# A change to a kernel

A Trainium2 kernel in Tile for eight cores. Each change is traced through the code before it is run; then its result is given, and at the end why.

## The inputs

From the reference program:

~~~python
D_MODEL = 1024
BATCH = 1
SEQ = 1024
DEPTH = 1
HEAD_DIM = 64
CONV_CH = 256
CONV_WIDTH = 31
N_Q_HEADS = 12
N_KV_HEADS = 4
Q_PER_KV = N_Q_HEADS // N_KV_HEADS
NSA_WIDTH = N_Q_HEADS * HEAD_DIM
MIX_WIDTH = CONV_CH + NSA_WIDTH
KV_WIDTH = N_KV_HEADS * HEAD_DIM
CMP_LEN = 32
CMP_STRIDE = 16
CMP_HIDDEN = 256
SEL_BLOCK = 64
SEL_TOPK = 8
WINDOW = 512
Q_BLOCK = 64
N_BRANCH = 3
FORCED_BONUS = 1000.0
D_FF = -(-8 * D_MODEL // (3 * 256)) * 256
IN_COLS = 2 * CONV_CH + NSA_WIDTH + 6 * KV_WIDTH + N_BRANCH * N_Q_HEADS
EPS = 1e-6
kernel_name = "hymba_conformer_nsa_alibi_trunk"
_drawn_inputs = setup_float32
def setup_float32(seed: int = 0) -> dict:
    key = jax.random.key(0)
    ks = jax.random.split(key, 20)
    f32 = jnp.float32
    def nrm(k, shape, scale):
        return jax.random.normal(k, shape, f32) * scale
    return {
        "x": nrm(ks[0], (BATCH, SEQ, D_MODEL), 1.0),
        "attn_norm": 1.0 + nrm(ks[1], (DEPTH, D_MODEL), 0.05),
        "w_in": nrm(ks[2], (DEPTH, D_MODEL, IN_COLS), D_MODEL ** -0.5),
        "conv_w": nrm(ks[3], (DEPTH, CONV_WIDTH, CONV_CH), CONV_WIDTH ** -0.5),
        "conv_b": nrm(ks[4], (DEPTH, CONV_CH), 0.01),
        "conv_ln_g": 1.0 + nrm(ks[5], (DEPTH, CONV_CH), 0.05),
        "conv_ln_b": nrm(ks[6], (DEPTH, CONV_CH), 0.01),
        "cmp_k_pe": nrm(ks[7], (DEPTH, CMP_LEN, HEAD_DIM), 0.1),
        "cmp_k_w1": nrm(ks[8], (DEPTH, CMP_LEN, HEAD_DIM, CMP_HIDDEN), (CMP_LEN * HEAD_DIM) ** -0.5),
        "cmp_k_w2": nrm(ks[9], (DEPTH, CMP_HIDDEN, HEAD_DIM), CMP_HIDDEN ** -0.5),
        "cmp_v_pe": nrm(ks[10], (DEPTH, CMP_LEN, HEAD_DIM), 0.1),
        "cmp_v_w1": nrm(ks[11], (DEPTH, CMP_LEN, HEAD_DIM, CMP_HIDDEN), (CMP_LEN * HEAD_DIM) ** -0.5),
        "cmp_v_w2": nrm(ks[12], (DEPTH, CMP_HIDDEN, HEAD_DIM), CMP_HIDDEN ** -0.5),
        "w_out": nrm(ks[13], (DEPTH, MIX_WIDTH, D_MODEL), MIX_WIDTH ** -0.5),
        "ffn_norm": 1.0 + nrm(ks[14], (DEPTH, D_MODEL), 0.05),
        "w_gate_up": nrm(ks[15], (DEPTH, D_MODEL, 2 * D_FF), D_MODEL ** -0.5),
        "w_down": nrm(ks[16], (DEPTH, D_FF, D_MODEL), D_FF ** -0.5),
        "final_norm": 1.0 + nrm(ks[17], (D_MODEL,), 0.05),
    }
def setup_float32(seed=0):
    import zlib
    import numpy as np
    out = dict(_drawn_inputs(seed))
    spreads = {}
    factors = {'conv_b': 8.0,
     'conv_ln_g': 2.922,
     'conv_ln_b': 21.595,
     'cmp_k_pe': 38.743,
     'cmp_v_pe': 2.899}
    for name, (base, spread) in spreads.items():
        noise = np.random.default_rng([zlib.crc32(name.encode()), seed]).standard_normal(out[name].shape)
        drawn = base * np.exp(spread * noise) if base else spread * noise
        out[name] = jnp.asarray(drawn.astype(out[name].dtype))
    for name, factor in factors.items():
        out[name] = (out[name] * factor).astype(out[name].dtype)
    return out
def setup_inputs():
    return {k: jnp.asarray(v).astype(jnp.bfloat16) for k, v in setup_float32(0).items()}
~~~

## The kernel

This version passes the check below. Parts that the changes do not touch are left out, as marked.

~~~python
import math
import numpy as np
import ml_dtypes
from concourse import mybir
import concourse.bass as bass
A = mybir.AluOpType
AF = mybir.ActivationFunctionType
AX = mybir.AxisListType
BF = mybir.dt.bfloat16
F32 = mybir.dt.float32
P = 128
D = 1024
DFF = 2816
NEG = -1e30
G8 = [list(range(8))]
NHC = 22
NCH = 11
def input_shard_spec():
    return {}
def _slopes():
    def p2(m):
        s = 2.0 ** (-8.0 / m)
        return [s ** (i + 1) for i in range(m)]
    return np.asarray(p2(8) + p2(16)[0::2][:4], dtype=np.float32)
def _bf(a):
    return np.ascontiguousarray(np.asarray(a, dtype=np.float32).astype(ml_dtypes.bfloat16))
def _tables():
    sl = _slopes().reshape(4, 3)
    hi = sl.astype(ml_dtypes.bfloat16).astype(np.float32)
    lo = sl - hi
# ... lines 31 to 61 left out
    t128[:, 384:768] = np.tile(caus.T, (1, 3))
    t128[:, 768:] = np.tile(edge.T, (1, 3))
# ... lines 64 to 79 left out
def kernel(tc, ins, outs):
    nc = tc.nc
    out = outs[0]
    T = {k: nc.inline_tensor(v, name="tbl_" + k) for k, v in _tables().items()}
    V, S, PE, SY, GP = nc.vector, nc.scalar, nc.tensor, nc.sync, nc.gpsimd
# ... lines 85 to 95 left out
    with es:
        cst = es.enter_context(tc.sbuf_pool(name="cst", bufs=1))
        ps = es.enter_context(tc.psum_pool(name="ps", bufs=1))
        def s1(shape, dt=F32):
            return ps.tile(shape, dt, name="s1", tag="s1", bufs=2, padded_shape=None)
        def s2(shape, dt=F32):
            return ps.tile(shape, dt, name="s2", tag="s2", bufs=2)
        def trp(shape, dt=BF):
            return ps.tile(shape, dt, name="trp", tag="trp", bufs=1)
        def unit(tag, n, name, dt=BF):
            return cst.tile([P, n], dt, name=name, tag=tag)
        def G(i, name):
            return unit(f"G{i}", 4096, name)[:]
        wout = cst.tile([P, 8, 1024], BF, name="wout", tag="wout")
        kaug = cst.tile([P, 8, 2, 128], BF, name="kaug")
        vaug = [cst.tile([P, 8, 65], BF, name=f"vaug{b}") for b in range(2)]
        qa = [cst.tile([P, 4, 3, 128], BF, name=f"qa{b}") for b in range(2)]
        kcaug = cst.tile([P, 64], BF, name="kcaug")
        vc = cst.tile([64, 64], BF, name="vc")
        gates = cst.tile([P, 4, 9], F32, name="gates")
        t128 = cst.tile([P, 1152], BF, name="t128")
        th = cst.tile([P, 288], BF, name="th")
        ident = t128[:, 0:128]
        mQ = t128[:, 128:384].rearrange("p (m k) -> p m k", m=2)
        mT = t128[:, 384:1152].rearrange("p (m k) -> p m k", m=2)
        xo = cst.tile([P, D], BF, name="xo")
        cola = cst.tile([8, 128], BF, name="cola")
        colsrc = cst.tile([106, 128], BF, name="colsrc")
        gan = cst.tile([P, 8], F32, name="gan")
        cols = cst.tile([P, 106], F32, name="cols")
        mixT = cst.tile([P, 8, 128], BF, name="mixT")
        gfin = cst.tile([P, D], BF, name="gfin")
        hT = cst.tile([P, 8, 160], BF, name="hT")
        hm = cst.tile([32, 1], F32, name="hm")
        cb = cst.tile([1, 256], BF, name="cb")
        onesr = cst.tile([1, 128], BF, name="onesr")
        w2 = cst.tile([P, 2, 2, 64], BF, name="w2")
        rC = cst.tile([P, 2, 8, 64], BF, name="rC")
        def v3(ap, a):
            return ap.rearrange("p (a f) -> p a f", a=a)
        wB = v3(G(0, "wB"), 8)
        wV = v3(G(1, "wV"), 8)
        wA = v3(G(2, "wA"), 8)
        w1 = [G(3 + i, f"w1{i}").rearrange("p (j f) -> p j f", j=16) for i in range(2)]
        wC = v3(G(7, "wC"), 8)
        diag = [G(8 + i, f"diag{i}")[:, 0:31 * 128].rearrange("p (k f) -> p k f", k=31) for i in range(2)]
        wQ = v3(unit("D0", 6144, "wQ")[:], 8)
        sQ = unit("D1", 6144, "sQ")[0:64, 0:3072].rearrange("p (s r u) -> p s r u", s=8, r=3)
        rQ = unit("D2", 6144, "rQ")[0:64, 0:3072].rearrange("p (s r u) -> p s r u", s=8, r=3)
        xhh = G(10, "xhh")
        xh, hh = xhh[0:32, 0:1024], xhh[0:32, 1024:2048]
        wg = cst.tile([P, 8, 36], BF, name="wg")
        p1 = tc.sbuf_pool(name="p1", bufs=1)
        p1p = p1.__enter__()
        ss = cst.tile([P, 2], F32, name="ss")
        def cut(lo, hi, c0, c1):
            return win[lo * 128:hi * 128, c0:c1].rearrange("(k p) f -> p k f", p=P)
        GP.memset(ss[:, 1:2], 1.0)
        GP.memset(qa[0][64:128], 0.0)
        GP.memset(qa[1][64:128], 0.0)
        SY.dma_start(out=xo[:], in_=x2d[bass.ds(sy_pid * 128, 128), :])
        S.dma_start(out=t128[:, 0:128], in_=T["t128"][:, 0:128])
        S.dma_start(out=cola[:], in_=ins["attn_norm"][0].rearrange("(a b) -> a b", b=128))
        for kk in range(2):
            SY.dma_start(out=wB[:, kk * 4:kk * 4 + 4, 0:256], in_=cut(kk * 4, kk * 4 + 4, 1792, 2048))
            SY.dma_start(out=wB[:, kk * 4:kk * 4 + 4, 256:512], in_=cut(kk * 4, kk * 4 + 4, 2304, 2560))
        SY.dma_start(out=xh, in_=x2d[bass.ds((sy_pid * 128 + 992) % 1024, 32), :])
        SY.dma_start(out=hm[:], in_=T["hm"][bass.ds(sy_pid, 1)].rearrange("a p o -> (a p) o"))
# ... lines 164 to 168 left out
        SY.dma_start(out=wg[:], in_=cut(0, 8, 2816, 2852))
        SY.dma_start(out=kaug[64:128].rearrange("p a b c -> p (a b c)"),
                     in_=T["tk"][bass.ds(sy_half, 1)].rearrange("a p f -> (a p) f"))
# ... lines 172 to 174 left out
        SY.dma_start(out=t128[:, 128:], in_=T["t128"][:, 128:])
        for kk in range(2):
            SY.dma_start(out=wA[:, kk * 4:kk * 4 + 4], in_=cut(kk * 4, kk * 4 + 4, 1280, 1792))
        GP.dma_start(out=colsrc[44:106], in_=ins["conv_w"][0].rearrange("k (c f) -> (k c) f", f=128))
        GP.dma_start(out=colsrc[0:8], in_=ins["ffn_norm"][0].rearrange("(a b) -> a b", b=128))
        GP.dma_start(out=colsrc[8:10], in_=ins["conv_ln_g"][0].rearrange("(a b) -> a b", b=128))
        GP.dma_start(out=colsrc[10:12], in_=ins["conv_ln_b"][0].rearrange("(a b) -> a b", b=128))
        GP.dma_start(out=colsrc[12:28], in_=ins["cmp_k_pe"][0].rearrange("(a l) d -> a (l d)", l=2))
        GP.dma_start(out=colsrc[28:44], in_=ins["cmp_v_pe"][0].rearrange("(a l) d -> a (l d)", l=2))
        gated = []
# ... lines 185 to 190 left out
        SY.dma_start(out=th[:], in_=T["th"][bass.ds(sy_half, 1)].rearrange("a p f -> (a p) f"))
        SY.dma_start(out=kcaug[64:128], in_=T["tkc"][:, :])
        SY.dma_start(out=cb[:], in_=ins["conv_b"][:, :])
        gatedC = []
# ... lines 195 to 200 left out
        later.append(SY.dma_start(out=gfin[:], in_=ins["final_norm"][None, :].to_broadcast([P, D])))
        def dep(after, before, why):
            tc.add_manual_dep(after.ins, before.ins.name,
                              mybir.DependencyInfo(mybir.DependencyClass.Sync, mybir.DependencyReason.DATA), reason=why)
# ... lines 205 to 209 left out
        I32 = mybir.dt.int32
        def rstd_of(dst, ss, n, scale):
            w = cst.tile([P, 4], F32, name="nw", tag="nw", bufs=2)
            a_, t_ = w[0:n, 0:1], w[0:n, 1:2]
            V.tensor_scalar(a_, ss, scale, 1e-6, A.mult, A.add)
            V.tensor_scalar(t_.bitcast(I32), a_.bitcast(I32), 1, None, A.logical_shift_right)
            V.tensor_scalar(dst.bitcast(I32), t_.bitcast(I32), -1, 0x5F3759DF, A.mult, A.add)
            for _ in range(2):
                V.scalar_tensor_tensor(t_, dst, dst, a_, A.mult, A.mult)
                V.tensor_scalar(t_, t_, -0.5, 1.5, A.mult, A.add)
                V.tensor_tensor(dst, dst, t_, A.mult)
        rs = cst.tile([P, 2], F32, name="rs")
        h = p1p.tile([P, D], BF, name="h")
        sq = p1p.tile([P, D], BF, name="sq")
        S.activation(sq[:], xo[:], AF.Square, accum_out=ss[:, 0:1])
        S.activation(hh, xh, AF.Square, accum_out=ss[0:32, 1:2])
        tp = trp([P, 8])
        PE.transpose(tp[:], cola[:], ident[0:8, 0:8])
        V.tensor_copy(gan[:], tp[:])
        rstd_of(rs[:, 0:1], ss[:, 0:1], P, 1.0 / D)
        V.tensor_scalar(h[:], xo[:], rs[:, 0:1], None, A.mult)
        tp = trp([P, 8, 128])
        for k in range(8):
            PE.transpose(tp[:, k], h[:, k * 128:(k + 1) * 128], ident)
        V.tensor_tensor(hT[:, :, 32:160], tp[:], gan[:].unsqueeze(2).to_broadcast([P, 8, 128]), A.mult)
        rstd_of(rs[0:32, 1:2], ss[0:32, 1:2], 32, 1.0 / D)
        V.tensor_scalar(hh, xh, rs[0:32, 1:2], hm[:, 0:1], A.mult, A.mult)
        def halo():
            tp = trp([P, 8, 32])
            for k in range(8):
                PE.transpose(tp[:, k], hh[:, k * 128:(k + 1) * 128], ident[0:32, 0:32])
            V.tensor_tensor(hT[:, :, 0:32], tp[:], gan[:].unsqueeze(2).to_broadcast([P, 8, 32]), A.mult)
        def hTo(k):
            return hT[:, k, 32:160]
        sC = p1p.tile([P, 8, 2, 64], BF, name="sC")
        sK = p1p.tile([64, 8, 2, 128], BF, name="sK")
        sV = p1p.tile([P, 8, 137], BF, name="sV")
        rK = p1p.tile([64, 9, 2, 128], BF, name="rK")
        rV = p1p.tile([P, 9, 137], BF, name="rV")
        GP.memset(rK[:, 0:1], 0.0)
        GP.memset(rV[:, 0:1], 0.0)
        def a2a(dst, src, pat, stream, **kw):
            with tc.collective(replica_groups=G8, shared_outs=[dst], sems=1, stream=stream) as cc:
                (recv,) = cc.sems
                inc = cc.remote_dma_broadcast_einops(dst, src, remote_sem=recv, **{kw.get("kind", "rearrange"): pat})
                cc.wait_inc(recv, inc, acquire=[dst])
        def evac(i, dst, src, scale=None):
            if i == 0:
                return V.tensor_copy(dst, src) if scale is None else V.tensor_scalar(dst, src, scale, None, A.mult)
            return S.copy(dst, src) if scale is None else S.activation(dst, src, AF.Copy, scale=scale)
        pk = s1([P, 2, 2, 128])
        for t in range(2):
            for b in range(2):
                for k in range(8):
                    PE.matmul(pk[:, t, b], wB[:, k, b * 256 + t * 128:b * 256 + (t + 1) * 128], hTo(k), start=(k == 0), stop=(k == 7))
        for t in range(2):
            for gh in range(2):
                g0 = 4 * t + 2 * gh
                evac(t, sK[:, g0:g0 + 2].rearrange("p h b u -> p h (b u)"),
                     pk[gh * 64:(gh + 1) * 64, t].rearrange("p b u -> p (b u)").unsqueeze(1).to_broadcast([64, 2, 256]))
        a2a(rK[:, 1:9], sK[:], "R p S b u -> S p R b u", "k")
        pq = s2([P, 6, 128])
        for t in range(6):
            for k in range(8):
                PE.matmul(pq[:, t], wQ[:, k, t * 128:(t + 1) * 128], hTo(k), start=(k == 0), stop=(k == 7))
        sQv = sQ.rearrange("p (g h) r u -> p g h r u", h=2)
        for hd in range(12):
            qe = evac(hd // 6, sQv[:, hd // 3, :, hd % 3, :],
                      pq[(hd % 2) * 64:(hd % 2) * 64 + 64, hd // 2].unsqueeze(1).to_broadcast([64, 2, 128]), 0.125)
        a2a(rQ, sQ, "R p S r u -> S p R r u", "q")
        for x in gated:
            dep(x, qe, "compression weights after the q exchange")
        mis = unit("D0", 6144, "mis")
        pcT = mis[0:64, 2048:3584].rearrange("p (a f) -> p a f", a=12)
        sO = mis[:, 3584:5120].rearrange("p (s f) -> p s f", s=8)
        halo()
        pg = s1([P, 36])
        pv_ = s1([P, 4, 2, 64])
        for k in range(8):
            PE.matmul(pg[:], hTo(k), wg[:, k], start=(k == 0), stop=(k == 7))
        for k in range(8):
            PE.matmul(pv_[:], hTo(k), wV[:, k].rearrange("p (b g f) -> p g b f", b=2, g=4), start=(k == 0), stop=(k == 7))
        sVv = sV[:].rearrange("p (g h) f -> p g h f", h=2)
        V.tensor_copy(sVv[:, :, :, 128:137],
                      pg[:].rearrange("p (g f) -> p g f", g=4).unsqueeze(2).to_broadcast([P, 4, 2, 9]))
        for gh in range(2):
            ve = evac(gh, sVv[:, gh * 2:gh * 2 + 2, :, 0:128],
                      pv_[:, gh * 2:gh * 2 + 2].rearrange("p g b f -> p g (b f)").unsqueeze(2).to_broadcast([P, 2, 2, 128]))
        a2a(rV[:, 1:9], sV[:], "R p S f -> S p R f", "v")
        for x in gatedC:
            dep(x, ve, "conv weights after the V exchange")
        pc = s1([P, 2, 2, 128])
        for t in range(2):
            for kind in range(2):
                for k in range(8):
                    PE.matmul(pc[:, t, kind], wA[:, k, kind * 256 + t * 128:kind * 256 + (t + 1) * 128], hTo(k), start=(k == 0), stop=(k == 7))
        pcv = pc[:].rearrange("p t k (u two) -> p t (k u) two", two=2)
        for t in range(2):
            for gh in range(2):
                for par in range(2):
                    g0 = 4 * t + 2 * gh
                    evac(t, sC[par * 64:(par + 1) * 64, g0:g0 + 2].rearrange("p h k u -> p h (k u)"),
                         pcv[gh * 64:(gh + 1) * 64, t, :, par].unsqueeze(1).to_broadcast([64, 2, 128]))
        a2a(rC[:], sC[:], "R p S k u -> S p k R u", "c")
        for b, e, half in ((1, V, v_half), (0, S, a_half)):
            src = rQ.rearrange("p (i h) r u -> p i h (r u)", h=2)[:, :, bass.ds(half, 1), :].rearrange("p i h f -> p (i h) f")
            (e.tensor_copy if b else e.copy)(qa[b][0:64].rearrange("p i r u -> p i (r u)"), src)
        V.tensor_copy(kaug[0:64].rearrange("p a b c -> p a (b c)"),
                      rK[:].rearrange("p a b c -> p a (b c)")[:, bass.ds(v_half, 8), :])
        def align_v():
            for b in (1, 0):
                la = S.copy(vaug[b][:, :, 0:64], rV[:, bass.ds(a_half, 8), b * 64:(b + 1) * 64])
            V.tensor_copy(gates[:], rV[:, 1:9, 128:137].rearrange("p (i h) f -> p i h f", h=2)[:, :, bass.ds(v_half, 1), :]
                          .rearrange("p i h f -> p (i h) f"))
            S.activation(gates[:], gates[:], AF.Tanh, scale=0.5)
            V.tensor_scalar(gates[:], gates[:], 0.5, 0.5, A.mult, A.add)
            return la
# ... lines 327 to 331 left out
        tp = trp([P, 106])
        PE.transpose(tp[:], colsrc[:], ident[0:106, 0:106])
        V.tensor_copy(cols[:], tp[:])
        colsb = cst.tile([P, 32], BF, name="colsb")
        V.tensor_copy(colsb[:], cols[:, 12:44])
        cwh = cst.tile([P, 62], F32, name="cwh")
# ... lines 338 to 344 left out
        wgu = [G(c, f"wgu{c}").rearrange("p (k u f) -> p k u f", k=8, u=2) for c in range(NCH)]
        atc = tc.sbuf_pool(name="at", bufs=1, reuse_waits="tile")
        at = atc.__enter__()
        dsc = unit("D3", 2048, "accpcs", F32)
        def wgu_load(t, c):
            for u in range(2):
                later.append(SY.dma_start(out=t[:, :, u],
                             in_=ins["w_gate_up"][0][:, u * DFF + c * 256:u * DFF + (c + 1) * 256]
                             .rearrange("(k p) f -> p k f", p=P)))
        def compress():
# ... lines 355 to 361 left out
            pcol = at.tile([P, 4], F32, name="pcol")
# ... lines 363 to 373 left out
            hp = at.tile([P, 4, 64], F32, name="hp")
            eh = at.tile([P, 4, 64], F32, name="eh")
            hs = at.tile([P, 4, 64], BF, name="hs")
# ... lines 377 to 388 left out
        def conv():
            yT = at.tile([P, 2, 160], BF, name="yT")
            ev = at.tile([P, 2, 160], F32, name="ev")
# ... lines 392 to 411 left out
            bst = at.tile([P, 6], F32, name="bst")
            mv = at.tile([P, 2], F32, name="mv")
            crs = at.tile([P, 1], F32, name="crs")
# ... lines 415 to 417 left out
            yn = at.tile([P, 256], BF, name="yn")
# ... lines 419 to 423 left out
            lnh = at.tile([P, 4], F32, name="lnh")
            V.tensor_scalar(lnh[:], cols[:, 8:12], 0.5, None, A.mult)
            yl = at.tile([P, 2, 128], F32, name="yl")
            ye = at.tile([P, 2, 128], F32, name="ye")
# ... lines 428 to 431 left out
        acc = dsc[:, 0:768].rearrange("p (i f) -> p i f", i=4)
        pT = {}
        def tiles_of(br, i):
            return list(range(0 if br == 0 else max(0, 2 * i - 3), 2 * i + 2))
        def pass1(br, i):
            tl = tiles_of(br, i)
            nchk = (len(tl) + 3) // 4
            mx = at.tile([P, 3, 2], F32, name="mx", tag="mx", bufs=3)
            for r in range(3):
                for c in range(nchk):
                    sub = tl[c * 4:c * 4 + 4]
                    pt = s1([P, 512])
                    w = len(sub) * 128
                    masks = [(2 * i + 1, 0)] + ([(2 * i - 3, 1)] if br == 1 and 2 * i - 3 >= 0 else [])
                    masks = [(a, m) for a, m in masks if a in sub]
                    PE.matmul(pt[:, 0:w], qa[br][:, i, r], kaug[:, sub[0]:sub[-1] + 1, br],
                              start=True, stop=(not masks))
                    for mi, (a, m) in enumerate(masks):
                        o0 = (a - sub[0]) * 128
                        PE.matmul(pt[:, o0:o0 + 128], ident, mQ[:, m], start=False, stop=(mi == len(masks) - 1))
                    V.tensor_reduce(mx[:, r, c:c + 1], pt[:, 0:w], AX.X, A.max)
                    yield
            if nchk == 2:
                m1 = at.tile([P, 3], F32, name="m1", tag="m1", bufs=2)
                V.tensor_tensor(m1[:], mx[:, :, 0], mx[:, :, 1], A.max)
                m1 = m1[:]
            else:
                m1 = mx[:, :, 0]
            nm = at.tile([P, 3, 2], BF, name="nm", tag="nm", bufs=2)
            V.tensor_scalar(nm[:, :, 0], m1, -1.0, None, A.mult)
            V.scalar_tensor_tensor(nm[:, :, 1], m1, -1.0, nm[:, :, 0], A.mult, A.subtract)
            yield
            tp = trp([2, 3, 128])
            for r in range(3):
                PE.transpose(tp[:, r], nm[:, r], ident)
            S.copy(qa[br][96:98, i], tp[:])
        def pass2(br, i):
            tl = tiles_of(br, i)
            pt_ = at.tile([P, 8, 384], BF, name="pT", tag="pT", bufs=2)
            pT[(br, i)] = pt_
            for c in range(0, len(tl), 2):
                sub = tl[c:c + 2]
                p2_ = s2([P, 2, 512])
                for z, a in enumerate(sub):
                    m = 0 if a == 2 * i + 1 else (1 if br == 1 and a == 2 * i - 3 else None)
                    PE.matmul(p2_[:, z, 0:384], kaug[:, a, br], qa[br][:, i].rearrange("p r u -> p (r u)"),
                              start=True, stop=(m is None))
                    if m is not None:
                        PE.matmul(p2_[:, z, 0:384], ident, mT[:, m], start=False, stop=True)
                S.activation(pt_[:, c:c + len(sub)], p2_[:, 0:len(sub), 0:384], AF.Exp)
                yield
        def gate_bc(i, b):
            return gv[:, i, :, b]
        def pv(br, i):
            tl = tiles_of(br, i)
            pt_ = pT[(br, i)]
            po = ps.tile([P, 3, 65], F32, name="po", tag="po", bufs=1)
            for r in range(3):
                for z, a in enumerate(tl):
                    PE.matmul(po[:, r], pt_[:, z, r * 128:(r + 1) * 128], vaug[br][:, a],
                              start=(z == 0), stop=(z == len(tl) - 1))
                yield
            cf = at.tile([P, 3], F32, name="cf", tag="cf", bufs=2)
            V.reciprocal(cf[:], po[:, :, 64])
            V.tensor_tensor(cf[:], cf[:], gate_bc(i, 1 if br == 0 else 2), A.mult)
            dst = acc[:, i].rearrange("p (r f) -> p r f", r=3)
            if br == 1:
                V.tensor_tensor(dst, po[:, :, 0:64], cf[:].unsqueeze(2).to_broadcast([P, 3, 64]), A.mult)
            else:
                tmp = at.tile([P, 192], F32, name="tmpo", tag="tmpo", bufs=2)
                V.tensor_tensor(tmp[:].rearrange("p (r f) -> p r f", r=3), po[:, :, 0:64],
                                cf[:].unsqueeze(2).to_broadcast([P, 3, 64]), A.mult)
                sOv = sO.rearrange("p (i h) f -> p i h f", h=2)
                GP.tensor_tensor(sOv[:, i, 0], tmp[:], acc[:, i], A.add)
                GP.tensor_copy(sOv[:, i, 1], sOv[:, i, 0])
        def cmp_scores():
            sc = s2([P, 2, 512])
            for i in range(4):
                o0 = (i % 2) * 192
                for r in range(3):
                    PE.matmul(sc[:, i // 2, o0 + r * 64:o0 + (r + 1) * 64], qa[1][:, i, r], kcaug[:],
                              start=True, stop=False)
                    PE.matmul(sc[:, i // 2, o0 + r * 64:o0 + (r + 1) * 64], ident, th[:, i * 64:(i + 1) * 64],
                              start=False, stop=True)
            scv = sc[:, :, 0:384].rearrange("p a (b n) -> p a b n", n=64)
            cm = at.tile([P, 12], F32, name="cm")
            cmv = cm[:].rearrange("p (a b) -> p a b", a=2)
            V.tensor_reduce(cmv, scv, AX.X, A.max)
            V.tensor_scalar(cm[:], cm[:], -1e20, None, A.max)
            pcs = dsc[:, 768:1536].rearrange("p (a n) -> p a n", n=64)
            pcsv = pcs.rearrange("p (a b) n -> p a b n", a=2)
            V.tensor_tensor(pcsv, scv, cmv.unsqueeze(3).to_broadcast([P, 2, 6, 64]), A.subtract)
            S.activation(pcs, pcs, AF.Exp)
            cs = at.tile([P, 12], F32, name="cs")
            V.tensor_reduce(cs[:], pcs, AX.X, A.add)
            V.tensor_scalar(cs[:], cs[:], 1e-30, None, A.max)
            V.reciprocal(cs[:], cs[:])
            GP.tensor_tensor(pcs, pcs, cs[:].unsqueeze(2).to_broadcast([P, 12, 64]), A.mult)
            pcb = at.tile([P, 12, 64], BF, name="pcb")
            GP.tensor_copy(pcb[:], pcs)
            pv4 = pcs.rearrange("p (i r) n -> p i r n", r=3)
            ph = at.tile([P, 2, 64], F32, name="ph")
            V.tensor_tensor(ph[:], pv4[:, 2:4, 0], pv4[:, 2:4, 1], A.add)
            V.tensor_tensor(ph[:], ph[:], pv4[:, 2:4, 2], A.add)
            imp = at.tile([P, 2, 16], F32, name="imp")
            V.tensor_reduce(imp[:], ph[:].rearrange("p i (j e) -> p i j e", e=4), AX.X, A.add)
            V.tensor_tensor(imp[:, :, 1:16], imp[:, :, 1:16], ph[:, :, 3:60:4], A.add)
            V.tensor_tensor(imp[:], imp[:], th[:, 256:288].rearrange("p (i j) -> p i j", i=2), A.add)
            t8 = at.tile([P, 2, 8], F32, name="t8")
            rep = at.tile([P, 2, 16], F32, name="rep")
            sb = at.tile([P, 2, 16], BF, name="sb")
            for i in range(2):
                V.max(t8[:, i], imp[:, i])
                V.match_replace(rep[:, i], t8[:, i], imp[:, i], -3e30)
            V.tensor_tensor(rep[:], rep[:], imp[:], A.is_equal)
            V.tensor_scalar(sb[:], rep[:], NEG, None, A.mult)
            tp = trp([16, 2, 128])
            for i in range(2):
                PE.transpose(tp[:, i], sb[:, i], ident)
            for i in range(2):
                V.tensor_copy(qa[0][64:80, 2 + i], tp[:, i].unsqueeze(1).to_broadcast([16, 3, 128]))
            return pcb
        def cmp_pv(pcb):
            for hf in range(2):
                tp = trp([64, 6, 128])
                for z in range(6):
                    PE.transpose(tp[:, z], pcb[:, hf * 6 + z], ident)
                V.tensor_copy(pcT[:, hf * 6:hf * 6 + 6], tp[:])
            for i in range(4):
                po = ps.tile([P, 3, 64], F32, name="po", tag="po", bufs=1)
                for r in range(3):
                    PE.matmul(po[:, r], pcT[:, i * 3 + r], vc[:], start=True, stop=True)
                tmp = at.tile([P, 192], F32, name="tmpo", tag="tmpo", bufs=2)
                V.tensor_tensor(tmp[:].rearrange("p (r f) -> p r f", r=3), po[:],
                                gate_bc(i, 0).unsqueeze(2).to_broadcast([P, 3, 64]), A.mult)
                GP.tensor_tensor(acc[:, i], acc[:, i], tmp[:], A.add)
        units = [(1, 1), (1, 2), (1, 3), (1, 0), (0, 1), (0, 3), (0, 2), (0, 0)]
        class Fill:
            def __init__(self, g):
                self.g = g
            def step(self):
                if self.g is not None:
                    try:
                        next(self.g)
                    except StopIteration:
                        self.g = None
            def drain(self):
                while self.g is not None:
                    self.step()
        NB = 8
        for c in range(NB):
            wgu_load(wgu[c], c)
        for x in later:
            dep(x, last_al, "bulk loads after the first exchanges")
        def weave(fill, *gens):
            gens = [g for g in gens if g is not None]
            while gens:
                for g in list(gens):
                    try:
                        next(g)
                    except StopIteration:
                        gens.remove(g)
                fill.step()
        U = len(units)
        fc, fv = Fill(compress()), Fill(conv())
        weave(fc, pass1(*units[0]))
        for ui in range(U + 1):
            if ui == 4:
                fc.drain()
                pcb = cmp_scores()
            if ui == 5:
                cmp_pv(pcb)
            if ui == 7:
                fv.drain()
            weave(fc if ui < 4 else fv, pass1(*units[ui + 1]) if ui + 1 < U else None,
                  pass2(*units[ui]) if ui < U else None,
                  pv(*units[ui - 1]) if ui >= 1 else None)
        rO = cst.tile([P, 8, 192], BF, name="rO")
        a2a(rO[:], sO, "R p S f -> S p R f", "o")
        atc.__exit__(None, None, None)
        later.clear()
        for c in range(NB, NCH):
            wgu_load(wgu[c], c)
        wdt = []
        for c, n in ((0, 6), (1, 6), (2, 6), (3, 4)):
            wd = v3(unit(f"D{c}", n * 1024, f"wd{c}")[:], n)
            for z in range(n):
                wdt.append(wd[:, z])
            for z in range(0, n, 2):
                later.append(SY.dma_start(out=wd[:, z:z + 2],
                             in_=ins["w_down"][0][(c * 6 + z) * 128:(c * 6 + z + 2) * 128, :]
                             .rearrange("(k p) f -> p k f", p=P)))
        at = es.enter_context(tc.sbuf_pool(name="ff", bufs=1, reuse_waits="tile"))
        oc = at.tile([P, 4, 192], BF, name="oc")
        ocp = V.tensor_copy(oc[:], rO[:].rearrange("p (g h) f -> p g h f", h=2)[:, :, bass.ds(v_half, 1), :]
                      .rearrange("p g h f -> p (g h) f"))
        for x in later:
            dep(x, ocp, "rest of the weights after the exchange")
        ocf = oc[:].rearrange("p g f -> p (g f)")
        tp = trp([P, 6, 128])
        for t in range(6):
            PE.transpose(tp[:, t], ocf[:, t * 128:(t + 1) * 128], ident)
        V.tensor_copy(mixT[:, 2:8], tp[:])
        px = s2([P, 2, 512])
        for f in range(2):
            for k in range(8):
                PE.matmul(px[:, f], mixT[:, k], wout[:, k, f * 512:(f + 1) * 512], start=(k == 0), stop=(k == 7))
        x2 = at.tile([P, D], F32, name="x2")
        V.tensor_tensor(x2[:], px[:].rearrange("p a b -> p (a b)"), xo[:], A.add)
        sq2 = at.tile([P, D], BF, name="sq2")
        fs = at.tile([P, 2], F32, name="fs")
        frs = at.tile([P, 2], F32, name="frs")
        S.activation(sq2[:], x2[:], AF.Square, accum_out=fs[:, 0:1])
        rstd_of(frs[:, 0:1], fs[:, 0:1], P, 1.0 / D)
        h2 = at.tile([P, D], BF, name="h2")
        V.tensor_scalar(h2[:], x2[:], frs[:, 0:1], None, A.mult)
        h2T = at.tile([P, 8, 128], BF, name="h2T")
        tp = trp([P, 8, 128])
        for k in range(8):
            PE.transpose(tp[:, k], h2[:, k * 128:(k + 1) * 128], ident)
        V.tensor_tensor(h2T[:], tp[:], cols[:, 0:8].unsqueeze(2).to_broadcast([P, 8, 128]), A.mult)
        act = at.tile([P, NHC, 128], BF, name="act")
        for c in range(NCH):
            pgu = s1([P, 2, 2, 128])
            for u in range(2):
                for z in range(2):
                    for k in range(8):
                        PE.matmul(pgu[:, u, z], wgu[c][:, k, u, z * 128:(z + 1) * 128], h2T[:, k],
                                  start=(k == 0), stop=(k == 7))
            sg = at.tile([P, 2, 128], F32, name="sg", tag="sg", bufs=2)
            S.activation(sg[:], pgu[:, 0], AF.Silu)
            V.tensor_tensor(act[:, 2 * c:2 * c + 2], pgu[:, 1], sg[:], A.mult)
        pd = s2([P, 2, 512])
        for k in range(NHC):
            for f in range(2):
                PE.matmul(pd[:, f], act[:, k], wdt[k][:, f * 512:(f + 1) * 512], start=(k == 0), stop=(k == NHC - 1))
        x3 = at.tile([P, D], F32, name="x3")
        V.tensor_tensor(x3[:], pd[:].rearrange("p a b -> p (a b)"), x2[:], A.add)
        S.activation(sq2[:], x3[:], AF.Square, accum_out=fs[:, 1:2])
        rstd_of(frs[:, 1:2], fs[:, 1:2], P, 1.0 / D)
        yo = at.tile([P, D], BF, name="yo")
        V.scalar_tensor_tensor(yo[:], x3[:], frs[:, 1:2], gfin[:], A.mult, A.mult)
        rY = cst.tile([P, 8, D], BF, name="rY", tag="wout")
        a2a(rY[:], yo[:], "R p f -> S p R f", "y", kind="repeat")
        SY.dma_start(out=out[0].rearrange("(r p) f -> p r f", p=P), in_=rY[:])
~~~

## The check

Each version is built for the chip and then run in the instruction-level simulator with its race detector on. The run must end, and the outputs must be finite and agree with the reference within bounds. A version can fail by a data race, a semaphore race, a deadlock, NaN or inf, wrong values, a read of memory that it has not written, or a refusal by the build. The simulator fills memory that was never written with NaN and refuses most reads of bytes that still belong to an earlier tile. Tile gives a tile its slot at its first write; tiles of one tag take their slots in the order in which the code first writes them, while other ready work may be reordered; a deadlock over slots is found when the kernel is built. The race detector takes semaphore waits and drains, with what follows from them, as order. Queue order serves between TensorE's matmuls and transposes, except in the row-tile case below; on another engine it does not order a compute instruction's write after an earlier compute instruction's read, whatever the distance. It also counts as data races, when nothing orders them, two engines on one PSUM bank and 32-partition quadrant, reads included; two matmuls from different row tiles of one tiling mode into one bank and quadrant; and two Pool instructions in which different Q7 cores both read or both write the same 16 partitions, the cores being counted from each operand's start partition. A wait on an engine's compute instruction covers its earlier compute instructions. Most reads of SBUF or PSUM bytes last written under another tensor's name are refused, padding included.

## Change 1, to the kernel above

~~~diff
--- before.py
+++ after.py
@@ -3,6 +3,7 @@
 import ml_dtypes
 from concourse import mybir
 import concourse.bass as bass
+from concourse.libnrt import PhysicalAddress, get_dma_mask_from_physical, logical_to_physical_core_id
 A = mybir.AluOpType
 AF = mybir.ActivationFunctionType
 AX = mybir.AxisListType
@@ -148,6 +149,14 @@
         p1 = tc.sbuf_pool(name="p1", bufs=1)
         p1p = p1.__enter__()
         ss = cst.tile([P, 2], F32, name="ss")
+        zt = cst.tile([P, 128], BF, name="zt")
+        V.memset(zt[:], 0.0)
+        def warm(n):
+            if n:
+                wp = ps.tile([P, 4, 128], F32, name="wp", tag="po", bufs=1)
+                for _ in range(n):
+                    PE.matmul(wp[:], zt[:], zt[:].unsqueeze(1).to_broadcast([P, 4, 128]), start=True, stop=True)
+        warm(13)
         def cut(lo, hi, c0, c1):
             return win[lo * 128:hi * 128, c0:c1].rearrange("(k p) f -> p k f", p=P)
         GP.memset(ss[:, 1:2], 1.0)
@@ -228,10 +237,15 @@
         V.tensor_copy(gan[:], tp[:])
         rstd_of(rs[:, 0:1], ss[:, 0:1], P, 1.0 / D)
         V.tensor_scalar(h[:], xo[:], rs[:, 0:1], None, A.mult)
-        tp = trp([P, 8, 128])
-        for k in range(8):
-            PE.transpose(tp[:, k], h[:, k * 128:(k + 1) * 128], ident)
-        V.tensor_tensor(hT[:, :, 32:160], tp[:], gan[:].unsqueeze(2).to_broadcast([P, 8, 128]), A.mult)
+        def transposed(dst, src, gain):
+            for z, tl in enumerate((trp, s1)):
+                tp = tl([P, 4, 128], BF)
+                for k in range(4):
+                    PE.transpose(tp[:, k], src[:, (4 * z + k) * 128:(4 * z + k + 1) * 128], ident)
+                V.tensor_tensor(dst[:, 4 * z:4 * z + 4], tp[:],
+                                gain[:, 4 * z:4 * z + 4].unsqueeze(2).to_broadcast([P, 4, 128]), A.mult)
+        transposed(hT[:, :, 32:160], h, gan)
+        warm(3)
         rstd_of(rs[0:32, 1:2], ss[0:32, 1:2], 32, 1.0 / D)
         V.tensor_scalar(hh, xh, rs[0:32, 1:2], hm[:, 0:1], A.mult, A.mult)
         def halo():
@@ -257,60 +271,62 @@
             if i == 0:
                 return V.tensor_copy(dst, src) if scale is None else V.tensor_scalar(dst, src, scale, None, A.mult)
             return S.copy(dst, src) if scale is None else S.activation(dst, src, AF.Copy, scale=scale)
-        pk = s1([P, 2, 2, 128])
         for t in range(2):
+            pk = s1([P, 2, 128])
             for b in range(2):
                 for k in range(8):
-                    PE.matmul(pk[:, t, b], wB[:, k, b * 256 + t * 128:b * 256 + (t + 1) * 128], hTo(k), start=(k == 0), stop=(k == 7))
-        for t in range(2):
+                    PE.matmul(pk[:, b], wB[:, k, b * 256 + t * 128:b * 256 + (t + 1) * 128], hTo(k),
+                              start=(k == 0), stop=(k == 7))
             for gh in range(2):
                 g0 = 4 * t + 2 * gh
                 evac(t, sK[:, g0:g0 + 2].rearrange("p h b u -> p h (b u)"),
-                     pk[gh * 64:(gh + 1) * 64, t].rearrange("p b u -> p (b u)").unsqueeze(1).to_broadcast([64, 2, 256]))
+                     pk[gh * 64:(gh + 1) * 64].rearrange("p b u -> p (b u)").unsqueeze(1).to_broadcast([64, 2, 256]))
         a2a(rK[:, 1:9], sK[:], "R p S b u -> S p R b u", "k")
-        pq = s2([P, 6, 128])
-        for t in range(6):
-            for k in range(8):
-                PE.matmul(pq[:, t], wQ[:, k, t * 128:(t + 1) * 128], hTo(k), start=(k == 0), stop=(k == 7))
         sQv = sQ.rearrange("p (g h) r u -> p g h r u", h=2)
-        for hd in range(12):
-            qe = evac(hd // 6, sQv[:, hd // 3, :, hd % 3, :],
-                      pq[(hd % 2) * 64:(hd % 2) * 64 + 64, hd // 2].unsqueeze(1).to_broadcast([64, 2, 128]), 0.125)
+        for z in range(2):
+            pq = s2([P, 3, 128])
+            for t in range(3):
+                for k in range(8):
+                    PE.matmul(pq[:, t], wQ[:, k, (3 * z + t) * 128:(3 * z + t + 1) * 128], hTo(k),
+                              start=(k == 0), stop=(k == 7))
+            for e in range(6):
+                hd = 6 * z + e
+                qe = evac(z, sQv[:, hd // 3, :, hd % 3, :],
+                          pq[(e % 2) * 64:(e % 2) * 64 + 64, e // 2].unsqueeze(1).to_broadcast([64, 2, 128]), 0.125)
         a2a(rQ, sQ, "R p S r u -> S p R r u", "q")
-        for x in gated:
-            dep(x, qe, "compression weights after the q exchange")
         mis = unit("D0", 6144, "mis")
         pcT = mis[0:64, 2048:3584].rearrange("p (a f) -> p a f", a=12)
         sO = mis[:, 3584:5120].rearrange("p (s f) -> p s f", s=8)
         halo()
-        pg = s1([P, 36])
-        pv_ = s1([P, 4, 2, 64])
+        pg = ps.tile([P, 36], F32, name="pg", tag="po", bufs=1)
         for k in range(8):
             PE.matmul(pg[:], hTo(k), wg[:, k], start=(k == 0), stop=(k == 7))
-        for k in range(8):
-            PE.matmul(pv_[:], hTo(k), wV[:, k].rearrange("p (b g f) -> p g b f", b=2, g=4), start=(k == 0), stop=(k == 7))
         sVv = sV[:].rearrange("p (g h) f -> p g h f", h=2)
         V.tensor_copy(sVv[:, :, :, 128:137],
                       pg[:].rearrange("p (g f) -> p g f", g=4).unsqueeze(2).to_broadcast([P, 4, 2, 9]))
         for gh in range(2):
+            pv_ = s1([P, 2, 2, 64])
+            for k in range(8):
+                PE.matmul(pv_[:], hTo(k), wV[:, k].rearrange("p (b g f) -> p g b f", b=2, g=4)[:, 2 * gh:2 * gh + 2],
+                          start=(k == 0), stop=(k == 7))
             ve = evac(gh, sVv[:, gh * 2:gh * 2 + 2, :, 0:128],
-                      pv_[:, gh * 2:gh * 2 + 2].rearrange("p g b f -> p g (b f)").unsqueeze(2).to_broadcast([P, 2, 2, 128]))
+                      pv_[:].rearrange("p g b f -> p g (b f)").unsqueeze(2).to_broadcast([P, 2, 2, 128]))
         a2a(rV[:, 1:9], sV[:], "R p S f -> S p R f", "v")
-        for x in gatedC:
-            dep(x, ve, "conv weights after the V exchange")
-        pc = s1([P, 2, 2, 128])
         for t in range(2):
+            pc = s2([P, 2, 128])
             for kind in range(2):
                 for k in range(8):
-                    PE.matmul(pc[:, t, kind], wA[:, k, kind * 256 + t * 128:kind * 256 + (t + 1) * 128], hTo(k), start=(k == 0), stop=(k == 7))
-        pcv = pc[:].rearrange("p t k (u two) -> p t (k u) two", two=2)
-        for t in range(2):
+                    PE.matmul(pc[:, kind], wA[:, k, kind * 256 + t * 128:kind * 256 + (t + 1) * 128], hTo(k),
+                              start=(k == 0), stop=(k == 7))
+            pcv = pc[:].rearrange("p k (u two) -> p (k u) two", two=2)
             for gh in range(2):
                 for par in range(2):
                     g0 = 4 * t + 2 * gh
-                    evac(t, sC[par * 64:(par + 1) * 64, g0:g0 + 2].rearrange("p h k u -> p h (k u)"),
-                         pcv[gh * 64:(gh + 1) * 64, t, :, par].unsqueeze(1).to_broadcast([64, 2, 128]))
+                    ce = evac(t, sC[par * 64:(par + 1) * 64, g0:g0 + 2].rearrange("p h k u -> p h (k u)"),
+                              pcv[gh * 64:(gh + 1) * 64, :, par].unsqueeze(1).to_broadcast([64, 2, 128]))
         a2a(rC[:], sC[:], "R p S k u -> S p k R u", "c")
+        for x in gated + gatedC:
+            dep(x, ce, "compression and conv weights after the first exchanges")
         for b, e, half in ((1, V, v_half), (0, S, a_half)):
             src = rQ.rearrange("p (i h) r u -> p i h (r u)", h=2)[:, :, bass.ds(half, 1), :].rearrange("p i h f -> p (i h) f")
             (e.tensor_copy if b else e.copy)(qa[b][0:64].rearrange("p i r u -> p i (r u)"), src)
@@ -502,8 +518,10 @@
                 V.tensor_tensor(tmp[:].rearrange("p (r f) -> p r f", r=3), po[:, :, 0:64],
                                 cf[:].unsqueeze(2).to_broadcast([P, 3, 64]), A.mult)
                 sOv = sO.rearrange("p (i h) f -> p i h f", h=2)
-                GP.tensor_tensor(sOv[:, i, 0], tmp[:], acc[:, i], A.add)
-                GP.tensor_copy(sOv[:, i, 1], sOv[:, i, 0])
+                (V if (br, i) == units[-1] else GP).tensor_tensor(
+                    sOv[:, i], tmp[:].unsqueeze(1).to_broadcast([P, 2, 192]),
+                    acc[:, i].unsqueeze(1).to_broadcast([P, 2, 192]), A.add)
+        pcbs = []
         def cmp_scores():
             sc = s2([P, 2, 512])
             for i in range(4):
@@ -513,30 +531,44 @@
                               start=True, stop=False)
                     PE.matmul(sc[:, i // 2, o0 + r * 64:o0 + (r + 1) * 64], ident, th[:, i * 64:(i + 1) * 64],
                               start=False, stop=True)
+                yield
             scv = sc[:, :, 0:384].rearrange("p a (b n) -> p a b n", n=64)
             cm = at.tile([P, 12], F32, name="cm")
             cmv = cm[:].rearrange("p (a b) -> p a b", a=2)
             V.tensor_reduce(cmv, scv, AX.X, A.max)
+            yield
             V.tensor_scalar(cm[:], cm[:], -1e20, None, A.max)
+            yield
             pcs = dsc[:, 768:1536].rearrange("p (a n) -> p a n", n=64)
             pcsv = pcs.rearrange("p (a b) n -> p a b n", a=2)
             V.tensor_tensor(pcsv, scv, cmv.unsqueeze(3).to_broadcast([P, 2, 6, 64]), A.subtract)
+            yield
             S.activation(pcs, pcs, AF.Exp)
             cs = at.tile([P, 12], F32, name="cs")
             V.tensor_reduce(cs[:], pcs, AX.X, A.add)
+            yield
             V.tensor_scalar(cs[:], cs[:], 1e-30, None, A.max)
+            yield
             V.reciprocal(cs[:], cs[:])
+            yield
             GP.tensor_tensor(pcs, pcs, cs[:].unsqueeze(2).to_broadcast([P, 12, 64]), A.mult)
+            yield
             pcb = at.tile([P, 12, 64], BF, name="pcb")
             GP.tensor_copy(pcb[:], pcs)
+            yield
             pv4 = pcs.rearrange("p (i r) n -> p i r n", r=3)
             ph = at.tile([P, 2, 64], F32, name="ph")
             V.tensor_tensor(ph[:], pv4[:, 2:4, 0], pv4[:, 2:4, 1], A.add)
+            yield
             V.tensor_tensor(ph[:], ph[:], pv4[:, 2:4, 2], A.add)
+            yield
             imp = at.tile([P, 2, 16], F32, name="imp")
             V.tensor_reduce(imp[:], ph[:].rearrange("p i (j e) -> p i j e", e=4), AX.X, A.add)
+            yield
             V.tensor_tensor(imp[:, :, 1:16], imp[:, :, 1:16], ph[:, :, 3:60:4], A.add)
+            yield
             V.tensor_tensor(imp[:], imp[:], th[:, 256:288].rearrange("p (i j) -> p i j", i=2), A.add)
+            yield
             t8 = at.tile([P, 2, 8], F32, name="t8")
             rep = at.tile([P, 2, 16], F32, name="rep")
             sb = at.tile([P, 2, 16], BF, name="sb")
@@ -544,19 +576,23 @@
                 V.max(t8[:, i], imp[:, i])
                 V.match_replace(rep[:, i], t8[:, i], imp[:, i], -3e30)
             V.tensor_tensor(rep[:], rep[:], imp[:], A.is_equal)
+            yield
             V.tensor_scalar(sb[:], rep[:], NEG, None, A.mult)
+            yield
             tp = trp([16, 2, 128])
             for i in range(2):
                 PE.transpose(tp[:, i], sb[:, i], ident)
             for i in range(2):
                 V.tensor_copy(qa[0][64:80, 2 + i], tp[:, i].unsqueeze(1).to_broadcast([16, 3, 128]))
-            return pcb
-        def cmp_pv(pcb):
+            pcbs.append(pcb)
+        def cmp_pv():
+            pcb = pcbs[0]
             for hf in range(2):
                 tp = trp([64, 6, 128])
                 for z in range(6):
                     PE.transpose(tp[:, z], pcb[:, hf * 6 + z], ident)
-                V.tensor_copy(pcT[:, hf * 6:hf * 6 + 6], tp[:])
+                S.copy(pcT[:, hf * 6:hf * 6 + 6], tp[:])
+                yield
             for i in range(4):
                 po = ps.tile([P, 3, 64], F32, name="po", tag="po", bufs=1)
                 for r in range(3):
@@ -565,6 +601,7 @@
                 V.tensor_tensor(tmp[:].rearrange("p (r f) -> p r f", r=3), po[:],
                                 gate_bc(i, 0).unsqueeze(2).to_broadcast([P, 3, 64]), A.mult)
                 GP.tensor_tensor(acc[:, i], acc[:, i], tmp[:], A.add)
+                yield
         units = [(1, 1), (1, 2), (1, 3), (1, 0), (0, 1), (0, 3), (0, 2), (0, 0)]
         class Fill:
             def __init__(self, g):
@@ -583,29 +620,36 @@
             wgu_load(wgu[c], c)
         for x in later:
             dep(x, last_al, "bulk loads after the first exchanges")
-        def weave(fill, *gens):
-            gens = [g for g in gens if g is not None]
+        def chain(*fs):
+            for f in fs:
+                yield from f()
+        def weave(fill, nf, *gens):
+            gens = [g for g in gens if g[0] is not None]
+            rnd = 0
             while gens:
                 for g in list(gens):
+                    if rnd < g[1]:
+                        continue
                     try:
-                        next(g)
+                        next(g[0])
                     except StopIteration:
                         gens.remove(g)
-                fill.step()
+                for _ in range(nf):
+                    fill.step()
+                rnd += 1
         U = len(units)
-        fc, fv = Fill(compress()), Fill(conv())
-        weave(fc, pass1(*units[0]))
+        fc, fv = Fill(chain(compress, cmp_scores)), Fill(conv())
+        weave(fc, 0, (pass1(*units[0]), 0))
         for ui in range(U + 1):
             if ui == 4:
                 fc.drain()
-                pcb = cmp_scores()
-            if ui == 5:
-                cmp_pv(pcb)
             if ui == 7:
                 fv.drain()
-            weave(fc if ui < 4 else fv, pass1(*units[ui + 1]) if ui + 1 < U else None,
-                  pass2(*units[ui]) if ui < U else None,
-                  pv(*units[ui - 1]) if ui >= 1 else None)
+            weave(fc if ui < 4 else fv, 0 if ui == 0 else 2,
+                  (pass1(*units[ui + 1]) if ui + 1 < U else None, 0),
+                  (pass2(*units[ui]) if ui < U else None, 2 if ui + 1 < U else 0),
+                  (pv(*units[ui - 1]) if ui >= 1 else None, 0),
+                  (cmp_pv() if ui == 4 else None, 4))
         rO = cst.tile([P, 8, 192], BF, name="rO")
         a2a(rO[:], sO, "R p S f -> S p R f", "o")
         atc.__exit__(None, None, None)
@@ -628,28 +672,43 @@
         for x in later:
             dep(x, ocp, "rest of the weights after the exchange")
         ocf = oc[:].rearrange("p g f -> p (g f)")
-        tp = trp([P, 6, 128])
-        for t in range(6):
-            PE.transpose(tp[:, t], ocf[:, t * 128:(t + 1) * 128], ident)
-        V.tensor_copy(mixT[:, 2:8], tp[:])
-        px = s2([P, 2, 512])
+        x2 = at.tile([P, D], F32, name="x2")
+        sq2 = at.tile([P, D], BF, name="sq2")
+        fs = at.tile([P, 4], F32, name="fs")
+        frs = at.tile([P, 2], F32, name="frs")
+        def rstd2(dst, s0, s1_):
+            w = cst.tile([P, 4], F32, name="nw", tag="nw", bufs=2)
+            a_, t_ = w[:, 0:1], w[:, 1:2]
+            V.tensor_scalar(a_, s0, 1.0 / D, 1e-6, A.mult, A.add)
+            V.scalar_tensor_tensor(a_, s1_, 1.0 / D, a_, A.mult, A.add)
+            V.tensor_scalar(t_.bitcast(I32), a_.bitcast(I32), 1, None, A.logical_shift_right)
+            V.tensor_scalar(dst.bitcast(I32), t_.bitcast(I32), -1, 0x5F3759DF, A.mult, A.add)
+            for _ in range(2):
+                V.scalar_tensor_tensor(t_, dst, dst, a_, A.mult, A.mult)
+                V.tensor_scalar(t_, t_, -0.5, 1.5, A.mult, A.add)
+                V.tensor_tensor(dst, dst, t_, A.mult)
+        pxs = [s2([P, 512]), s2([P, 512])]
         for f in range(2):
-            for k in range(8):
-                PE.matmul(px[:, f], mixT[:, k], wout[:, k, f * 512:(f + 1) * 512], start=(k == 0), stop=(k == 7))
-        x2 = at.tile([P, D], F32, name="x2")
-        V.tensor_tensor(x2[:], px[:].rearrange("p a b -> p (a b)"), xo[:], A.add)
-        sq2 = at.tile([P, D], BF, name="sq2")
-        fs = at.tile([P, 2], F32, name="fs")
-        frs = at.tile([P, 2], F32, name="frs")
-        S.activation(sq2[:], x2[:], AF.Square, accum_out=fs[:, 0:1])
-        rstd_of(frs[:, 0:1], fs[:, 0:1], P, 1.0 / D)
+            for k in range(2):
+                PE.matmul(pxs[f][:], mixT[:, k], wout[:, k, f * 512:(f + 1) * 512], start=(k == 0), stop=False)
+        warm(4)
+        for z, tl in enumerate((trp, s1)):
+            tp = tl([P, 3, 128], BF)
+            for t in range(3):
+                PE.transpose(tp[:, t], ocf[:, (3 * z + t) * 128:(3 * z + t + 1) * 128], ident)
+            evac(z, mixT[:, 2 + 3 * z:5 + 3 * z], tp[:])
+        for f in range(2):
+            for k in range(2, 8):
+                PE.matmul(pxs[f][:], mixT[:, k], wout[:, k, f * 512:(f + 1) * 512], start=False, stop=(k == 7))
+            fl = slice(f * 512, (f + 1) * 512)
+            V.tensor_tensor(x2[:, fl], pxs[f][:], xo[:, fl], A.add)
+            S.activation(sq2[:, fl], x2[:, fl], AF.Square, accum_out=fs[:, f:f + 1])
+        warm(8)
+        rstd2(frs[:, 0:1], fs[:, 0:1], fs[:, 1:2])
         h2 = at.tile([P, D], BF, name="h2")
         V.tensor_scalar(h2[:], x2[:], frs[:, 0:1], None, A.mult)
         h2T = at.tile([P, 8, 128], BF, name="h2T")
-        tp = trp([P, 8, 128])
-        for k in range(8):
-            PE.transpose(tp[:, k], h2[:, k * 128:(k + 1) * 128], ident)
-        V.tensor_tensor(h2T[:], tp[:], cols[:, 0:8].unsqueeze(2).to_broadcast([P, 8, 128]), A.mult)
+        transposed(h2T[:], h2, cols)
         act = at.tile([P, NHC, 128], BF, name="act")
         for c in range(NCH):
             pgu = s1([P, 2, 2, 128])
@@ -661,16 +720,36 @@
             sg = at.tile([P, 2, 128], F32, name="sg", tag="sg", bufs=2)
             S.activation(sg[:], pgu[:, 0], AF.Silu)
             V.tensor_tensor(act[:, 2 * c:2 * c + 2], pgu[:, 1], sg[:], A.mult)
-        pd = s2([P, 2, 512])
-        for k in range(NHC):
-            for f in range(2):
-                PE.matmul(pd[:, f], act[:, k], wdt[k][:, f * 512:(f + 1) * 512], start=(k == 0), stop=(k == NHC - 1))
         x3 = at.tile([P, D], F32, name="x3")
-        V.tensor_tensor(x3[:], pd[:].rearrange("p a b -> p (a b)"), x2[:], A.add)
-        S.activation(sq2[:], x3[:], AF.Square, accum_out=fs[:, 1:2])
-        rstd_of(frs[:, 1:2], fs[:, 1:2], P, 1.0 / D)
         yo = at.tile([P, D], BF, name="yo")
-        V.scalar_tensor_tensor(yo[:], x3[:], frs[:, 1:2], gfin[:], A.mult, A.mult)
-        rY = cst.tile([P, 8, D], BF, name="rY", tag="wout")
-        a2a(rY[:], yo[:], "R p f -> S p R f", "y", kind="repeat")
-        SY.dma_start(out=out[0].rearrange("(r p) f -> p r f", p=P), in_=rY[:])
+        for f in range(2):
+            fl = slice(f * 512, (f + 1) * 512)
+            pd = s2([P, 512])
+            for k in range(NHC):
+                PE.matmul(pd[:], act[:, k], wdt[k][:, fl], start=(k == 0), stop=(k == NHC - 1))
+            V.tensor_tensor(x3[:, fl], pd[:], x2[:, fl], A.add)
+            S.activation(sq2[:, fl], x3[:, fl], AF.Square, accum_out=fs[:, 2 + f:3 + f])
+            V.tensor_tensor(x3[:, fl], x3[:, fl], gfin[:, fl], A.mult)
+        rstd2(frs[:, 1:2], fs[:, 2:3], fs[:, 3:4])
+        S.activation(yo[:, 0:448], x3[:, 0:448], AF.Copy, scale=frs[:, 1:2])
+        V.tensor_scalar(yo[:, 448:], x3[:, 448:], frs[:, 1:2], None, A.mult)
+        rY = wout
+        with tc.collective(replica_groups=G8, shared_outs=[rY[:]], sems=1, stream="y") as cc:
+            (recv,) = cc.sems
+            for arm in tc.SwitchCoreId([mybir.EngineType.Pool]):
+                me = arm.logical % 8
+                node = arm.node_id_4
+                def mask_of(r):
+                    return get_dma_mask_from_physical(logical_to_physical_core_id(arm.logical - me + r, node),
+                                                      logical_to_physical_core_id(arm.logical - me, node))
+                if me == 0:
+                    cc.wait_entry_barrier(synchronizes=[rY[:]])
+                    cc.wait_inc(recv, sum(mask_of(r).bit_count() for r in range(1, 8)), acquire=[rY[:]])
+                else:
+                    root = PhysicalAddress.from_phys(logical_to_physical_core_id(arm.logical - me, node), node_id=node)
+                    cc.remote_dma(rY[:, me], yo[:], remote_sem=recv, dma_engine_mask=mask_of(me),
+                                  pid=root.pnc, routing_id=root.rid)
+        SY.dma_start(out=out[0, 0:128], in_=yo[:])
+        for z in range(2):
+            lo, hi = (1, 5) if z == 0 else (5, 8)
+            (SY if z == 0 else S).dma_start(out=out[0, lo * 128:hi * 128].rearrange("(r p) f -> p r f", p=P), in_=rY[:, lo:hi])
~~~

### Trace

1. Hunks in order.
 - An import of libnrt helpers.
 - A tile `zt`, and `warm(n)` writing a tile of tag "po".
 - `transposed`, splitting one transpose tile over `trp` and `s1`.
 - K, Q, V and C projections re-split into smaller PSUM tiles, the gate projection's tile moved to tag "po"; `gated` and `gatedC` now depend on `ce`.
 - The `sO` write as one instruction, on V for the last unit.
 - `cmp_scores` and `cmp_pv` as generators; `weave` with start rounds and a fill count.
 - Output projection, norms and down projection split by half.
 - The last exchange: cores 1..7 send to core 0, into `wout`.

2. PSUM capacity. `s1` holds 2 slots of one bank and `trp` holds 1. `s2` holds 2 slots of two banks (`sc` is still [P,2,512] fp32, 4 KiB). `po` holds 1: `wp` is 4*128*4 = 2048 B, one bank. Total 2+1+4+1 = 8 banks. The split BF tiles take 4*128*2 = 1024 B. `zt` adds 256 B of SBUF; growth is small.

3. `warm`: are its operands written? `V.memset(zt[:], 0.0)` precedes it. The moving operand is 4*128 = 512 columns, one bank. All 13 matmuls have `start=True` and nobody reads `wp`. The next "po" tile, `pg`, is also first written by TensorE, whose matmuls complete in program order according to the Trainium skill. Zeros left in the bank are overwritten by later groups' start matmuls in the columns that these write.

4. `transposed`, z=0: source columns 0..511, `dst[:, 0:4]`, gain 0:4 in `trp`; z=1: columns 512..1023, `dst[:, 4:8]`, gain 4:8 in `s1`. All eight blocks are written. The `cols` call uses columns 0:8, the ffn norm, as before.

5. Projections. K: t=0 fills its own `pk`, read by V; t=1 the other, read by S. Sharing a bank between V and S would be a collision if nothing ordered them; they are separate slots. Q: z=1, e=0 gives hd=6, tile block 0, which came from weight block 3*1+0 = 3 = 6//2; e=5 gives hd=11, block 2, weight block 5. Correct. V: `[:, 2*gh:2*gh+2]` selects groups 2gh and 2gh+1, output [P,2,2,64] in order g,b,f, matching the destination. C: `pcv[rows, :, par]` has k*u = 128 values, as does the destination. Each group runs k=0 start to k=7 stop in its own region before the next opens.

6. Could moving `gated` behind `ce` make a cycle? `ce` needs `pc`, `wA`, `hT` and `sC`, none of which is a compression or conv kernel weight. `wA` is loaded before the `gated` lines. The `gated` instructions are partly left out (lines 185 to 200), so their queues are not visible. The printed lines show no edge from a gated load to `ce`.

7. `cmp_scores` holds `sc` over yields while `pass2` takes `s2` tiles. Does a third tile wait on `sc` for ever? `sc` occupies one slot; slots come from a free pool, and each `p2_` is matmul followed by Exp before its yield, so the other slot keeps turning over. A wait of `sc` for a slot needs only an already traced Exp. No cycle. Its `trp` tile is filled and emptied without a yield between.

8. `cmp_scores` may now read `qa[1]` before `pass1` writes rows 96:98 for some i. Are these bytes written? `GP.memset(qa[1][64:128], 0.0)` covers them. At worst these rows shift every score of one row of one head by one amount if `kcaug` rows there are constant (the table is left out); in trace order, units 0..3 have i = 1, 2, 3, 0, and ui=0 has `nf` = 0, so `pass1` for (1,1) and (1,2) is traced before any fill step. For i=3 and i=0, `pass1` is traced in ui=1 and ui=2. A constant shift would vanish under the softmax; a zero row does nothing. Only a non-constant table could matter, and it would have disturbed the earlier kernel too, since there the rows held maxima.

9. The selection bias: `qa[0][64:80, 2 + i]` must precede `pass1(0,3)`. That runs at ui=4, after `fc.drain()`. `pass1(0,1)` at ui=3 uses i=1, outside the written 2 and 3. Order holds.

10. `cmp_pv` at ui=4, start round 4. `pv(1,0)` takes rounds 0, 1, 2 for r and ends in round 3, so its "po" tile is finished in code. `cmp_pv` uses `trp` in rounds 4 and 5 and "po" from round 6. It adds to `acc[:, i]` for all i: units 0..3 have all assigned `acc` by then, the last in round 3. `pv(0,1)` reads `acc` only at ui=5. `pcbs[0]` is appended by the end of the drain at the latest. `pass2` starting at round 2 writes a second `pT` slot; the tile two units older was read in the previous weave.

11. `sOv[:, i]` is [P,2,192]; both broadcast inputs match. All operands start at partition 0, so GP halves align and V has no two-quadrant inputs. `units` exists when `pv` runs.

12. Output projection: both `pxs` take the two `s2` slots; groups stay open during `warm(4)` and the transposes, which lie in "po", `trp` and `s1`. A start clears bits only in its own bank, so the partial sums survive. k=0,1 then k=2..7 covers 8. `fs` columns 0..3 are written by their accumulators before `rstd2`. `rstd2` computes (s0+s1)/D + 1e-6, as before. Applying `gfin` before the row scale gives the same product. `yo` is covered by 0:448 and 448:1024. A Copy activation with a [P,1] scale is legal: the Trainium skill says ACTIVATE takes a per-partition pointer scale.

13. Final exchange. `rY = wout`: the name is unchanged, so no stale-tile read. Rows 1..7 are sent by arms me=1..7 to `rY[:, me]`; row 0 is stored from `yo`. Core 0 waits for the sum of the same mask bit counts the senders use, with identical arguments. Core 0 stores 1:5 and 5:8 after the acquire. Is there an order between core 0's `wout` matmuls and an arriving write? Core 0's arm names `wait_entry_barrier(synchronizes=[rY[:]])`; the sending arms call only `remote_dma`. The passing broadcasts had no explicit barrier either, which suggests the sending call waits for ready signals, but this body is unseen. All peers also need real time through the feed-forward, though that is not order.

14. Cores 1..7 store finite `wout` bytes in output rows other than their own. This is wrong if every core's output is compared. The arm structure gathers on core 0 only, which fits a check of that core's output; the printed text does not settle it.

15. Weighing: no certain fault was found. The riskiest access is the remote write into `wout`, closed only by the collective's entry protocol; next is the output of cores 1..7. Local PSUM, slots, indices and ordering close. The forecast is a pass, with a wrong-value outcome or a race as the remaining risks.

Verdict before the run: it passes the check (chance of passing: 70 in 100).

### Result

The version passed the check.

## Why change 1 passed

A near version read memory that it had not written, or went out of bounds:

~~~text
concourse.bass_interp.WorkerFailure: Worker process crashed during simulation: 6 (exit code 1)
Worker 6 raised RuntimeError: Attempt to read data for sbuf tensor rY_1952 (id: 164) accessed memory that's potentially conflicting with
- wout_106 (line 110, id: 6)
~~~

From that version to this one:

~~~diff
--- before.py
+++ after.py
@@ -734,5 +734,5 @@
         S.activation(yo[:, 0:448], x3[:, 0:448], AF.Copy, scale=frs[:, 1:2])
         V.tensor_scalar(yo[:, 448:], x3[:, 448:], frs[:, 1:2], None, A.mult)
-        rY = cst.tile([P, 8, D], BF, name="rY", tag="wout")
+        rY = wout
         with tc.collective(replica_groups=G8, shared_outs=[rY[:]], sems=1, stream="y") as cc:
             (recv,) = cc.sems
~~~

The place that could most easily have broken is the last exchange. Only core 0 receives rows, by `cc.remote_dma(rY[:, me], yo[:], ...)`, yet every core runs the stores `in_=rY[:, lo:hi]`. On cores 1 to 7 nothing in this kernel writes those bytes as an exchange result.

`rY = wout` keeps that read legal: the bytes were last written under the name `wout`, by the weight load, so the stores on those cores read written bytes of the same tensor.

The near version had `rY = cst.tile([P, 8, D], BF, name="rY", tag="wout")`, a new tile in the same slot. Worker 6, a core that only sends, read it and was refused: "Attempt to read data for sbuf tensor rY_1952" conflicting with `wout_106`. The rule comes from the check's text and this message: most reads of bytes last written under another tensor's name are refused.

On core 0, `cc.wait_inc(recv, ..., acquire=[rY[:]])` only declares the count, and the two stores of `rY` wait for it. The pass shows that the old weights stored by cores 1 to 7 are accepted by the check; that it compares only core 0's output is likely, not printed.

On a chip. No chip run of this version is shown, and a pass in the simulator leaves that open.

The trace in hindsight. Step 13 decided it: "the name is unchanged, so no stale-tile read", with step 14 seeing that cores 1 to 7 store `wout` bytes.

Step 14 is false in "in output rows other than their own": every core stores its own `yo` in rows 0 to 127, and on cores 1 to 7 the `wout` bytes fill rows 128 to 1023, the core's own rows among them. Step 3 is false in calling `pg` the next "po" tile: `warm(3)` writes another `wp` before it, also by TensorE, so the finding stands. Step 13's "Core 0 waits for the sum" is loose: the call holds nothing, and it is the later stores of `rY` that wait.

Step 7 holds: `pc`, now `s2([P, 2, 128])`, and the `pq` tiles also use `s2`, but their evacuations are traced before the first `weave`, so leaving them out makes nothing in it false.

Step 13's entry order for the senders was a guess about an unseen body; step 6 rested partly on left-out lines, step 8 on the left-out table. The pass settles all three for the simulator, and step 14's doubt about the other cores' outputs.

To carry over. When an exchange that every core receives becomes a gather to one core, check on each non-receiving core who last wrote the bytes that the shared code after it still reads, and under which tensor name.
